# A change to a kernel

A Trainium2 kernel in Tile for eight cores. Each change is traced through the code before it is run; then its result is given, and at the end why.

## The inputs

From the reference program:

~~~python
D_MODEL = 2048
BATCH = 1
SEQ = 256
DEPTH = 1
DEC_BATCH = 1
DEC_SEQ = 256
PAST_LEN = 128
D_MIX = D_MODEL
W_RG = D_MIX // 2
RG_BLOCKS = 4
RG_BS = W_RG // RG_BLOCKS
RG_C = 8.0
CONV_W = 4
CONV_LEFT = 2
GLA_HEADS = 4
GLA_DV = (D_MIX - W_RG) // GLA_HEADS
GLA_DK = GLA_DV // 2
GK_RANK = 16
GATE_NORM = 16.0
CHUNK = 64
D_FF = 4 * D_MODEL
EPS = 1e-6
QK_W = GLA_HEADS * GLA_DK
V_W = GLA_HEADS * GLA_DV
P_IN = 2 * W_RG + 2 * QK_W + 2 * V_W + 2 * GK_RANK
kernel_name = 'hymba_style_rglru_gla_encoder'
_drawn_inputs = setup_float32
def setup_float32(seed: int = 0) -> dict:
    key = jax.random.key(0)
    ks = jax.random.split(key, 32)
    f32 = jnp.float32
    def nrm(k, shape, scale):
        return scale * jax.random.normal(k, shape, f32)
    def gain(k, n):
        return 1.0 + 0.05 * jax.random.normal(k, (DEPTH, n), f32)
    def lam(k):
        u = jax.random.uniform(k, (DEPTH, W_RG), f32, 0.9, 0.999)
        sg = u ** (1.0 / RG_C)
        return jnp.log(sg) - jnp.log1p(-sg)
    return {
        'x_prompt': jax.random.normal(ks[0], (BATCH, SEQ, D_MODEL), f32),
        'x_sample': jax.random.normal(ks[1], (DEC_BATCH, DEC_SEQ, D_MODEL), f32),
        'norm_mix_pre': gain(ks[2], D_MODEL),
        'w_in': nrm(ks[3], (DEPTH, D_MODEL, P_IN), D_MODEL ** -0.5),
        'rg_conv_w': nrm(ks[4], (DEPTH, CONV_W, W_RG), CONV_W ** -0.5),
        'rg_conv_b': nrm(ks[5], (DEPTH, W_RG), 0.02),
        'rg_a_w_fwd': nrm(ks[6], (DEPTH, RG_BLOCKS, RG_BS, RG_BS), RG_BS ** -0.5),
        'rg_a_b_fwd': nrm(ks[7], (DEPTH, W_RG), 0.02),
        'rg_i_w_fwd': nrm(ks[8], (DEPTH, RG_BLOCKS, RG_BS, RG_BS), RG_BS ** -0.5),
        'rg_i_b_fwd': nrm(ks[9], (DEPTH, W_RG), 0.02),
        'rg_lambda_fwd': lam(ks[10]),
        'rg_a_w_bwd': nrm(ks[11], (DEPTH, RG_BLOCKS, RG_BS, RG_BS), RG_BS ** -0.5),
        'rg_a_b_bwd': nrm(ks[12], (DEPTH, W_RG), 0.02),
        'rg_i_w_bwd': nrm(ks[13], (DEPTH, RG_BLOCKS, RG_BS, RG_BS), RG_BS ** -0.5),
        'rg_i_b_bwd': nrm(ks[14], (DEPTH, W_RG), 0.02),
        'rg_lambda_bwd': lam(ks[15]),
        'gla_gk_w_fwd': nrm(ks[16], (DEPTH, GK_RANK, QK_W), GK_RANK ** -0.5),
        'gla_gk_b_fwd': nrm(ks[17], (DEPTH, QK_W), 0.1),
        'gla_gk_w_bwd': nrm(ks[18], (DEPTH, GK_RANK, QK_W), GK_RANK ** -0.5),
        'gla_gk_b_bwd': nrm(ks[19], (DEPTH, QK_W), 0.1),
        'gla_norm': gain(ks[20], GLA_DV),
        'w_out': nrm(ks[21], (DEPTH, D_MIX, D_MODEL), D_MIX ** -0.5),
        'norm_mix_post': gain(ks[22], D_MODEL),
        'norm_ffn_pre': gain(ks[23], D_MODEL),
        'w_up': nrm(ks[24], (DEPTH, D_MODEL, D_FF), D_MODEL ** -0.5),
        'w_down': nrm(ks[25], (DEPTH, D_FF, D_MODEL), D_FF ** -0.5),
        'norm_ffn_post': gain(ks[26], D_MODEL),
    }
def setup_float32(seed=0):
    import zlib
    import numpy as np
    out = dict(_drawn_inputs(seed))
    spreads = {}
    factors = {'rg_a_b_fwd': 40.523,
     'rg_i_b_fwd': 23.885,
     'rg_a_b_bwd': 42.371,
     'rg_i_b_bwd': 21.993,
     'gla_gk_b_fwd': 3.536,
     'gla_gk_b_bwd': 3.623}
    for name, (base, spread) in spreads.items():
        noise = np.random.default_rng([zlib.crc32(name.encode()), seed]).standard_normal(out[name].shape)
        drawn = base * np.exp(spread * noise) if base else spread * noise
        out[name] = __import__('jax').numpy.asarray(drawn.astype(out[name].dtype))
    for name, factor in factors.items():
        out[name] = (out[name] * factor).astype(out[name].dtype)
    return out
def setup_inputs():
    return {k: jnp.asarray(v).astype(jnp.bfloat16) for k, v in setup_float32(0).items()}
~~~

## The kernel

This version passes the check below.

~~~python
import ml_dtypes
import numpy as np
import concourse.bass as bass
from concourse import mybir
F32 = mybir.dt.float32
BF = mybir.dt.bfloat16
ACT = mybir.ActivationFunctionType
OP = mybir.AluOpType
G8 = [list(range(8))]
D = 2048
EPS = 1e-6
NB = ("core_a", "core_b")
ALL = ("core_a", "core_b", "hbm")
def input_shard_spec():
    s = {
        "rg_conv_w": (None, None, NB),
        "rg_conv_b": (None, NB),
        "gla_gk_w_fwd": (None, None, NB),
        "gla_gk_w_bwd": (None, None, NB),
        "gla_gk_b_fwd": (None, NB),
        "gla_gk_b_bwd": (None, NB),
        "w_up": (None, None, ALL),
        "w_down": (None, ALL, None),
    }
    for d in ("fwd", "bwd"):
        s["rg_a_w_" + d] = (None, NB, None, None)
        s["rg_i_w_" + d] = (None, NB, None, None)
        s["rg_a_b_" + d] = (None, NB)
        s["rg_i_b_" + d] = (None, NB)
        s["rg_lambda_" + d] = (None, NB)
    return s
def _consts():
    ident = np.eye(128, dtype=np.float32)
    z = np.zeros((128, 136), np.float32)
    za = np.zeros((128, 132), np.float32)
    for p in range(128):
        r, t = p // 16, p % 16
        z[p, t * 8 + 7] = 1
        za[p, (r % 2) * 64 + t * 4 + 3] = 1
    mx = np.ones((128, 128), np.float32)
    my = np.zeros((128, 64), np.float32)
    for j in range(128):
        for i in range(128):
            if j // 64 == i // 64:
                mx[j, i] = 1.0 if i >= j else 0.0
        for i in range(64):
            my[j, i] = 1.0 if i <= j % 64 else 0.0
    i = np.arange(128)
    bs4 = (i[:, None] // 4 == i[None, :] // 4).astype(np.float32)
    bs8 = (i[:, None] // 8 == i[None, :] // 8).astype(np.float32)
    return np.concatenate([ident, mx, my, z, za, bs4, bs8], 1).astype(ml_dtypes.bfloat16)
def kernel(tc, ins, outs):
    nc = tc.nc
    V, S, P, T, Q = nc.vector, nc.scalar, nc.gpsimd, nc.tensor, nc.sync
    pid = nc.partition_id()
    n256 = (pid // 2) * 256
    n128 = (pid // 2) * 128
    s_id = pid & 1
    xs = [ins["x_prompt"], ins["x_sample"]]
    cm_d = nc.inline_tensor(_consts(), name="c_cm")
    ET = mybir.EngineType
    with tc.sbuf_pool(name="sb", bufs=1) as pool, tc.sbuf_pool(name="wk", bufs=2) as wk, \
            tc.psum_pool(name="pm", bufs=5) as pm, tc.psum_pool(name="pt", bufs=2) as pt, \
            tc.psum_pool(name="ps", bufs=1) as ps, \
            tc.manual_schedule(engines={ET.PE, ET.Activation, ET.DVE, ET.Pool, ET.SP}):
        def sb(shape, dt, name, tag=None):
            return pool.tile(shape, dt, name=name, tag=tag or name)
        def mm_tile():
            return pm.tile([128, 512], F32, name="mm")
        prm_r = [sb([12, 128], BF, "prm_r%d" % i) for i in range(2)]
        r0 = 0
        prm_ops = []
        def prow_load(ap, n):
            nonlocal r0
            prm_ops.append((r0, n, ap))
            r0 += n
            return r0 - n
        def rows(nm):
            return ins[nm][0].rearrange("(m c) -> m c", c=128)
        i_cw = prow_load(ins["rg_conv_w"][0].rearrange("j (m c) -> (j m) c", c=128), 8)
        i_cb = prow_load(rows("rg_conv_b"), 2)
        i_gkb, i_ab, i_lam = [], [], []
        for d in ("fwd", "bwd"):
            i_gkb.append(prow_load(rows("gla_gk_b_" + d), 1))
        for d in ("fwd", "bwd"):
            i_ab.append(prow_load(rows("rg_a_b_" + d), 2))
            prow_load(rows("rg_i_b_" + d), 2)
        for d in ("fwd", "bwd"):
            i_lam.append(prow_load(rows("rg_lambda_" + d), 2))
        assert r0 == 24
        idt = sb([128, 128], BF, "idt")
        P.dma_start(out=idt[:], in_=cm_d[:, 0:128])
        cmb = sb([128, 844], BF, "cmb")
        ident, maskX, maskY = idt[:], cmb[:, 128:256], cmb[:, 256:320]
        Z, ZA = cmb[:, 320:456], cmb[:, 456:588]
        w_in = ins["w_in"][0].rearrange("(k p) c -> p k c", p=128)
        def win(off, n, name, eng=Q, split=1):
            t = sb([128, 16, n], BF, name)
            for i in range(split):
                ks = slice(i * 16 // split, (i + 1) * 16 // split)
                eng.dma_start(out=t[:, ks], in_=w_in[:, ks, off])
            return t
        w_lr = win(slice(5120, 5152), 32, "w_lr", S)
        gkw = sb([32, 2, 128], BF, "gkw")
        V.memset(gkw[:], 0.0)
        prow = sb([16, 128], BF, "prow")
        P.dma_start(out=prow[:], in_=ins["norm_mix_pre"][0].rearrange("(r c) -> r c", c=128))
        P.dma_start(out=gkw[0:16, 0, :], in_=ins["gla_gk_w_fwd"][0])
        P.dma_start(out=gkw[16:32, 1, :], in_=ins["gla_gk_w_bwd"][0])
        for i, (a, n, ap) in enumerate(prm_ops):
            (S if i < 3 else P).dma_start(out=prm_r[a // 12][a % 12:a % 12 + n, :], in_=ap)
        rgw = [sb([128, 2, 256], BF, "rgw%d" % i) for i in range(4)]
        def load_rgw(i):
            nm = "rg_%s_w_%s" % (("a", "i")[i % 2], ("fwd", "bwd")[i // 2])
            Q.dma_start(out=rgw[i][:], in_=ins[nm][0, 0].rearrange("(k p) c -> p k c", p=128))
        x_sb = sb([128, 2, D], BF, "x_sb")
        def load_x(s):
            for a in range(2):
                Q.dma_start(out=x_sb[:, a, :], in_=xs[s][0, a * 128:(a + 1) * 128, :], cond=(s_id == s))
        load_x(0)
        load_x(1)
        w_rx = win(bass.ds(n256, 256), 256, "w_rx", S, 2)
        prow2 = sb([18, 128], BF, "prow2")
        Q.dma_start(out=prow2[0:16, :], in_=rows("norm_ffn_pre"))
        Q.dma_start(out=prow2[16:18, :], in_=rows("gla_norm"))
        w_qk = sb([128, 2, 16, 128], BF, "w_q")
        Q.dma_start(out=w_qk[:, 0], in_=w_in[:, :, bass.ds(n128 + 2048, 128)])
        for i in range(4):
            load_rgw(i)
        w_gt = win(bass.ds(n256 + 1024, 256), 256, "w_gt", Q, 2)
        Q.dma_start(out=w_qk[:, 1], in_=w_in[:, :, bass.ds(n128 + 2560, 128)])
        w_q, w_k = w_qk[:, 0], w_qk[:, 1]
        w_g = win(bass.ds(n256 + 4096, 256), 256, "w_g")
        w_v = win(bass.ds(n256 + 3072, 256), 256, "w_v")
        Q.dma_start(out=cmb[:, 128:844], in_=cm_d[:, 128:844])
        wpost = sb([128, 512], BF, "wpost")
        def load_wpost(j):
            Q.dma_start(out=wpost[j::4], in_=ins["norm_mix_post"][0:1, j * 512:(j + 1) * 512].to_broadcast([32, 512]))
        wfin = sb([128, 256], BF, "wfin")
        def load_wfin(j):
            Q.dma_start(out=wfin[j::8], in_=ins["norm_ffn_post"][0:1, j * 256:(j + 1) * 256].to_broadcast([16, 256]))
        xres = sb([128, 2, 512], BF, "xres")
        for s in range(2):
            Q.dma_start(out=xres[s * 64:s * 64 + 64, :, :],
                        in_=xs[s][0, bass.ds(pid * 32, 32), :].rearrange("(h t) (j f) -> (t j) h f", h=2, j=4))
            load_wpost(2 * s)
            load_wpost(2 * s + 1)
        w_o = sb([128, 4, D], BF, "w_o")
        wod = ins["w_out"][0]
        for h in range(2):
            Q.dma_start(out=w_o[:, 2 * h:2 * h + 2, :],
                        in_=wod[bass.ds(n256 + 1024 * h, 256), :].rearrange("(k p) c -> p k c", p=128))
        w_u = sb([128, 16, 1024], BF, "w_u")
        wud = ins["w_up"][0].rearrange("(k p) c -> p k c", p=128)
        def load_wu(eng, c):
            eng.dma_start(out=w_u[:, :, c * 256:(c + 1) * 256], in_=wud[:, :, c * 256:(c + 1) * 256])
        for c in range(2):
            load_wu(Q, c)
            for j in range(4):
                load_wfin(4 * c + j)
        epsb = sb([128, 1], F32, "epsb")
        V.memset(epsb[:], EPS)
        oneb = sb([128, 1], F32, "oneb")
        V.memset(oneb[:], 16.0 + 2.0 ** -19)
        dum = sb([128, 1], F32, "dum")
        S.activation(dum[:], epsb[:], ACT.Abs_reciprocal_sqrt)
        onesf = sb([128, 128], F32, "onesf")
        V.memset(onesf[:], 1.0)
        onesb = sb([128, 128], BF, "onesb")
        V.memset(onesb[:], 1.0)
        ones1 = sb([128, 256], F32, "ones1")
        V.memset(ones1[:], 1.0)
        PC = sb([128, 2, 257], F32, "PC")
        V.memset(PC[:, :, 0:1], 0.0)
        xp = sb([128, 2, 259], BF, "xp")
        V.memset(xp[:, :, 0:2], 0.0)
        V.memset(xp[:, :, 258:259], 0.0)
        warm = wk.tile([128, D], BF, name="part")
        V.memset(warm[:, 0:512], 0.0)
        pw = mm_tile()
        def warm_up(n):
            for _ in range(n):
                T.matmul(pw[:], warm[:, 0:128], warm[:, 0:512], start=True, stop=True)
        warm_up(4)
        identf = sb([128, 128], F32, "identf")
        V.tensor_copy(identf[:], ident)
        wpT = sb([128, 16], F32, "wpT")
        t0 = ps.tile([128, 16], BF, name="small")
        T.transpose(t0[:], prow[:], ident[0:16, 0:16])
        V.tensor_copy(wpT[:], t0[:])
        warm_up(4)
        xT = sb([128, 16, 256], BF, "xT")
        ss = sb([128, 4], F32, "ss")
        tps = [pm.tile([128, 4, 2, 128], BF, name="mm") for _ in range(4)]
        pl = pt.tile([32, 256], F32, name="tp")
        def squares(a, i):
            junk = wk.tile([128, D], BF, name="part")
            S.activation(junk[:, 0:1024], x_sb[:, a, i * 1024:(i + 1) * 1024], ACT.Square,
                         accum_out=ss[:, 2 * i + a:2 * i + a + 1])
        for a in range(2):
            ts = slice(a * 128, (a + 1) * 128)
            for g in range(4):
                for k in range(4):
                    kk = g * 4 + k
                    T.transpose(tps[g][:, k, a, :], x_sb[:, a, kk * 128:(kk + 1) * 128], ident)
                if g == 3:
                    for k in range(4):
                        kk = g * 4 + k
                        S.activation(xT[:, kk, ts], tps[g][:, k, a, :], ACT.Copy, scale=wpT[:, kk:kk + 1])
                else:
                    V.tensor_tensor(xT[:, g * 4:g * 4 + 4, ts], tps[g][:, :, a, :],
                                    wpT[:, g * 4:g * 4 + 4].unsqueeze(2).to_broadcast([128, 4, 128]), OP.mult)
            if a == 0:
                squares(0, 0)
        for a in range(2):
            ts = slice(a * 128, (a + 1) * 128)
            for k in range(16):
                T.matmul(pl[:, ts], w_lr[:, k, :], xT[:, k, ts], start=(k == 0), stop=(k == 15))
        squares(0, 1)
        squares(1, 0)
        junk = wk.tile([128, D], BF, name="part")
        xh = x_sb[:, 1, 1024:2048]
        V.tensor_tensor_reduce(junk[:, 0:1024], xh, xh, 1.0, 0.0, OP.mult, OP.add, ss[:, 3:4])
        V.tensor_tensor(ss[:, 0:2], ss[:, 0:2], ss[:, 2:4], OP.add)
        rt = sb([128, 2], F32, "rt")
        S.activation(rt[:], ss[:, 0:2], ACT.Abs_reciprocal_sqrt, bias=epsb[:], scale=1.0 / D)
        S.activation(dum[:], epsb[:], ACT.Exp)
        def proj(w, m0, m, ps_out):
            for k in range(16):
                T.matmul(ps_out, w[:, k, m0:m0 + m], xT[:, k, :], start=(k == 0), stop=(k == 15))
        def half(m):
            return slice(m * 256, (m + 1) * 256)
        px = [mm_tile() for _ in range(2)]
        prm = sb([128, 24], F32, "prm")
        def prm_load(i):
            t1 = ps.tile([128, 12], BF, name="small")
            T.transpose(t1[:], prm_r[i][:], ident[0:12, 0:12])
            V.tensor_copy(prm[:, i * 12:i * 12 + 12], t1[:])
        prm_load(0)
        dg = sb([128, 2, 128], F32, "dg")
        rbp = ps.tile([128, 256], F32, name="small")
        for a in range(2):
            V.tensor_scalar(dg[:, a, :], identf[:], rt[:, a:a + 1], None, OP.mult)
        for kb in range(2):
            for m in range(2):
                for k in range(kb * 8, kb * 8 + 8):
                    T.matmul(px[m][:, 0:256], w_rx[:, k, m * 128:(m + 1) * 128], xT[:, k, :], start=(k == 0), stop=(k == 15))
                if kb == 1 and m == 0:
                    for a in range(2):
                        T.matmul(rbp[:, a * 128:(a + 1) * 128], onesf[:], dg[:, a, :], start=True, stop=True)
                    rb = sb([128, 256], F32, "rb")
                    V.tensor_copy(rb[:], rbp[:])
        lrT = sb([32, 256], BF, "lrT")
        V.tensor_tensor(lrT[:], pl[:], rb[0:32, :], OP.mult)
        for m in range(2):
            V.tensor_tensor(xp[:, m, 2:258], px[m][:, 0:256], rb[:], OP.mult)
        cdg = sb([128, 8, 128], BF, "cdg")
        for i in range(8):
            V.tensor_scalar(cdg[:, i, :], ident, prm[:, i_cw + i:i_cw + i + 1], None, OP.mult)
        prm_load(1)
        hb_ = sb([128, 8], F32, "hb_")
        V.tensor_scalar(hb_[:], prm[:, i_ab[0]:i_ab[0] + 8], 0.5, None, OP.mult)
        pg = mm_tile()
        for d in range(2):
            T.matmul(pg[:, half(d)], gkw[:, d, :], lrT[:], start=True, stop=True)
        yb = sb([128, 516], F32, "yb")
        ya = sb([128, 516], F32, "ya")
        for d in range(2):
            V.tensor_scalar(yb[:, half(d)], pg[:, half(d)], prm[:, i_gkb[d]:i_gkb[d] + 1], None, OP.add)
        V.tensor_copy(yb[:, 512:516], prm[:, i_lam[0]:i_lam[0] + 4])
        S.activation(ya[:], yb[:], ACT.Abs)
        S.activation(ya[:], ya[:], ACT.Exp, scale=-1.0)
        S.activation(ya[:], ya[:], ACT.Ln, bias=1.0)
        S.activation(dum[:], epsb[:], ACT.Exp)
        pq = mm_tile()
        proj(w_q, 0, 128, pq[:, 0:256])
        pc = mm_tile()
        xc = sb([128, 2, 256], BF, "xc")
        for m in range(2):
            for j in range(4):
                T.matmul(pc[:, half(m)], cdg[:, j * 2 + m, :], xp[:, m, j:j + 256], start=(j == 0), stop=(j == 3))
        qk = sb([128, 2, 256], F32, "qk")
        V.scalar_tensor_tensor(qk[:, 0, :], pq[:, 0:256], 128 ** -0.5, rb[:], OP.mult, OP.mult)
        for m in range(2):
            V.tensor_scalar(xc[:, m, :], pc[:, half(m)], prm[:, i_cb + m:i_cb + m + 1], None, OP.add)
        V.scalar_tensor_tensor(yb[:], yb[:], 0.0, ya[:], OP.min, OP.subtract)
        hc = sb([128, 4], F32, "hc")
        V.tensor_scalar(hc[:], yb[:, 512:516], 4.0, None, OP.mult)
        for d in range(2):
            V.tensor_tensor_scan(PC[:, d, 1:257], ones1[:], yb[:, half(d)], 0.0, OP.mult, OP.add)
        Rr = sb([128, 2, 2, 128], F32, "Rr")
        refs = PC[:, :, 64:193:128].unsqueeze(3).to_broadcast([128, 2, 2, 128])
        P.tensor_tensor(Rr[:, 0], PC[:, 0, 1:257].rearrange("p (b t) -> p b t", b=2), refs[:, 0], OP.subtract)
        P.tensor_tensor(Rr[:, 1], refs[:, 1], PC[:, 1, 0:256].rearrange("p (b t) -> p b t", b=2), OP.subtract)
        cx = sb([128, 2, 2], F32, "cx")
        V.tensor_tensor(cx[:], PC[:, :, 128:193:64], PC[:, :, 64:129:64], OP.subtract)
        gz = sb([128, 2, 256], BF, "gz")
        gw = sb([128, 2, 256], BF, "gw")
        pgt0 = mm_tile()
        proj(w_gt, 0, 128, pgt0[:, 0:256])
        V.scalar_tensor_tensor(gz[:, 0, :], pgt0[:, 0:256], -1.0, rb[:], OP.mult, OP.mult)
        rg_all = sb([128, 12, 256], F32, "rg_all")
        a_t, rs_t, ix_t = rg_all[:, 0:4], rg_all[:, 4:8], rg_all[:, 8:12]
        ths = []
        th_all = sb([128, 4, 2, 256], F32, "th_all", tag="hall0")
        for c in range(4):
            d, m = c // 2, c % 2
            pr = mm_tile()
            th = th_all[:, c]
            for g in range(2):
                for k in range(2):
                    T.matmul(pr[:, half(g)], rgw[d * 2 + g][:, k, m * 128:(m + 1) * 128], xc[:, k, :],
                             start=(k == 0), stop=(k == 1))
            for g in range(2):
                S.activation(th[:, g, :], pr[:, half(g)], ACT.Tanh, scale=0.5,
                             bias=hb_[:, d * 4 + g * 2 + m:d * 4 + g * 2 + m + 1])
            ths.append(th)
            V.scalar_tensor_tensor(ix_t[:, c], th[:, 1, :], 1.0, xc[:, m, :], OP.add, OP.mult)
        for c in range(4):
            S.activation(a_t[:, c], ths[c][:, 0, :], ACT.Exp, scale=hc[:, c:c + 1], bias=hc[:, c:c + 1])
            P.tensor_tensor(rs_t[:, c], a_t[:, c], a_t[:, c], OP.mult)
        pgt1 = mm_tile()
        proj(w_gt, 128, 128, pgt1[:, 0:256])
        V.scalar_tensor_tensor(gz[:, 1, :], pgt1[:, 0:256], -1.0, rb[:], OP.mult, OP.mult)
        V.tensor_tensor(gw[:], gz[:], gz[:], OP.mult)
        V.tensor_scalar(gw[:], gw[:], 0.044715, 1.0, OP.mult, OP.add)
        V.tensor_tensor(gw[:], gw[:], gz[:], OP.mult)
        EF_t = sb([128, 2, 2, 256], F32, "EF", tag="hall0")
        EF = [EF_t[:, i] for i in range(2)]
        FF = [sb([128, 2, 256], BF, "FF%d" % i) for i in range(2)]
        FX = [[sb([128, 128], BF, "FX%d%d" % (i, d)) for d in range(2)] for i in range(2)]
        for i in range(2):
            S.activation(EF[i], Rr[:].rearrange("p d b t -> p d (b t)"), ACT.Exp, scale=(1.0 - 2 * i) / 16)
        S.activation(cx[:], cx[:], ACT.Exp, scale=1.0 / 16)
        def factors(i, eng):
            eng.tensor_tensor(FF[i][:], qk[:, i, :].unsqueeze(1).to_broadcast([128, 2, 256]), EF[i], OP.mult)
            for d in range(2):
                blk = 1 - d if i == 0 else d
                eng.tensor_scalar(FX[i][d][:], FF[i][:, d, blk * 128:blk * 128 + 128], cx[:, d, blk:blk + 1], None, OP.mult)
        factors(0, P)
        S.activation(gw[:], gw[:], ACT.Tanh, scale=-0.7978845608028654)
        sz = sb([128, 2, 256], BF, "sz")
        st = sb([128, 2, 256], BF, "st")
        psgs = []
        for m in range(2):
            psg = mm_tile()
            proj(w_g, m * 128, 128, psg[:, 0:256])
            psgs.append(psg)
        V.tensor_tensor(sz[:, 0, :], psgs[0][:, 0:256], rb[:], OP.mult)
        S.activation(st[:, 0, :], sz[:, 0, :], ACT.Tanh, scale=0.5)
        for c in range(4):
            V.scalar_tensor_tensor(ix_t[:, c], rs_t[:, c], 1.0, ix_t[:, c], OP.subtract, OP.mult)
        V.scalar_tensor_tensor(gw[:], gw[:], 1.0, gz[:], OP.add, OP.mult)
        V.tensor_tensor(sz[:, 1, :], psgs[1][:, 0:256], rb[:], OP.mult)
        S.activation(st[:, 1, :], sz[:, 1, :], ACT.Tanh, scale=0.5)
        S.activation(dum[:], epsb[:], ACT.Abs_reciprocal_sqrt)
        for m in range(2):
            S.activation(rs_t[:, m::2], rs_t[:, m::2], ACT.Abs_reciprocal_sqrt, scale=-16.0, bias=oneb[:])
        bsum = sb([128, 128], F32, "bsum")
        V.tensor_copy(bsum[:], cmb[:, 588:716])
        bsum8 = sb([128, 128], F32, "bsum8")
        V.tensor_copy(bsum8[:], cmb[:, 716:844])
        prm2 = sb([128, 18], F32, "prm2")
        t2_ = ps.tile([128, 18], BF, name="small")
        T.transpose(t2_[:], prow2[:], ident[0:18, 0:18])
        V.tensor_copy(prm2[:], t2_[:])
        wfT = prm2[:, 0:16]
        gnh = sb([128, 2], F32, "gnh")
        V.tensor_scalar(gnh[:], prm2[:, 16:18], 0.5, None, OP.mult)
        pk = mm_tile()
        proj(w_k, 0, 128, pk[:, 0:256])
        V.scalar_tensor_tensor(st[:], st[:], 1.0, sz[:], OP.add, OP.mult)
        V.tensor_tensor(qk[:, 1, :], pk[:, 0:256], rb[:], OP.mult)
        factors(1, V)
        A = [sb([128, 256], BF, "A%d" % j) for j in range(2)]
        mm = lambda o, l, r: T.matmul(o, l, r, start=True, stop=True)
        def scores(blk):
            qF, kF, qB, kB = [FF[i][:, d, blk * 128:(blk + 1) * 128] for d, i in ((0, 0), (0, 1), (1, 0), (1, 1))]
            pa = pt.tile([128, 192], F32, name="tp")
            mm(pa[:, 64:128], kF, qF[:, 64:128])
            mm(pa[0:64, 0:64], kF[:, 0:64], qF[:, 0:64])
            mm(pa[64:128, 0:64], kB[:, 64:128], qB[:, 0:64])
            mm(pa[0:64, 128:192], kB[:, 0:64], qB[:, 0:64])
            mm(pa[64:128, 128:192], kB[:, 64:128], qB[:, 64:128])
            t2 = wk.tile([128, 64], BF, name="t2")
            dst = A[blk][:, blk * 128:(blk + 1) * 128]
            V.tensor_tensor(dst, pa[:, 0:128], maskX, OP.mult)
            V.tensor_tensor(t2[:], pa[:, 128:192], maskY, OP.mult)
            for h in range(2):
                dq = A[blk][h * 64:h * 64 + 64, blk * 128 + h * 64:blk * 128 + h * 64 + 64]
                V.tensor_tensor(dq, dq, t2[h * 64:h * 64 + 64, :], OP.add)
        vt = sb([128, 2, 256], BF, "vt")
        def vproj(a):
            pv = mm_tile()
            for k in range(16):
                T.matmul(pv[:, 0:256], xT[:, k, a * 128:(a + 1) * 128], w_v[:, k, :], start=(k == 0), stop=(k == 15))
            S.activation(vt[:, a, :], pv[:, 0:256], ACT.Copy, scale=rt[:, a:a + 1])
        us = {}
        def rg_u(d, m):
            c = d * 2 + m
            us[d, m] = wk.tile([128, 256], F32, name="u_", bufs=4)
            P.tensor_tensor(us[d, m][:], ix_t[:, c], rs_t[:, c], OP.mult)
        def rg_scan(m):
            for d in range(2):
                u, a_ = us[d, m], a_t[:, d * 2 + m]
                if d == 0:
                    V.tensor_tensor_scan(u[:], a_, u[:], 0.0, OP.mult, OP.add)
                else:
                    V.tensor_tensor_scan(u[:, ::-1], a_[:, ::-1], u[:, ::-1], 0.0, OP.mult, OP.add)
            hm = wk.tile([128, 256], F32, name="hsum")
            V.tensor_tensor(hm[:], us[0, m][:], us[1, m][:], OP.add)
            return hm
        mixT = sb([128, 4, 2, 8, 16], BF, "mixT")
        def tok(ap):
            return ap.rearrange("p (s h t) -> p s h t", s=8, h=2)
        def mix(i):
            return mixT[:, i, :, :, :].rearrange("p h s t -> p s h t")
        for m in range(2):
            for d in range(2):
                rg_u(d, m)
        vproj(0)
        hm0 = rg_scan(0)
        scores(0)
        scores(1)
        for d in range(2):
            j, i = (0, 1) if d == 0 else (1, 0)
            pa = mm_tile()
            T.matmul(pa[:, 0:128], FX[1][d][:], FX[0][d][:], start=True, stop=True)
            S.copy(A[j][:, i * 128:(i + 1) * 128], pa[:, 0:128])
        vproj(1)
        V.tensor_tensor(mix(0), tok(hm0[:]), tok(gw[:, 0, :]), OP.mult)
        hm1 = rg_scan(1)
        V.tensor_tensor(mix(1), tok(hm1[:]), tok(gw[:, 1, :]), OP.mult)
        po = mm_tile()
        for m in range(2):
            for j in range(2):
                T.matmul(po[:, half(m)], vt[:, j, m * 128:(m + 1) * 128], A[j][:], start=(j == 0), stop=(j == 1))
        osq = sb([128, 2, 256], BF, "osq")
        S.activation(osq[:], po[:].rearrange("p (m t) -> p m t", m=2), ACT.Square)
        pcsA = [mm_tile() for _ in range(4)] + [pt.tile([128, 256], F32, name="tp")]
        def wout(pcs, h, ks, c):
            lo, hi = ((0, 512), (512, 1024), (1024, 1536), (1536, 1792), (1792, 2048))[c]
            for k in ks:
                T.matmul(pcs[c][:, 0:hi - lo], mixT[:, k, h, :, :].rearrange("p s t -> p (s t)"),
                         w_o[:, k, lo:hi], start=(k == 0), stop=(k == 3))
        for c in range(5):
            wout(pcsA, 0, (0,), c)
        pss = ps.tile([128, 256], F32, name="small")
        for m in range(2):
            T.matmul(pss[:], onesb[:], osq[:, m, :], start=(m == 0), stop=(m == 1))
        ro = sb([128, 256], F32, "ro")
        S.activation(ro[:], pss[:], ACT.Abs_reciprocal_sqrt, scale=1.0 / 256, bias=epsb[:])
        for c in range(5):
            wout(pcsA, 0, (1,), c)
        og = sb([128, 2, 256], F32, "og")
        for m in range(2):
            V.scalar_tensor_tensor(og[:, m, :], po[:, half(m)], gnh[:, m:m + 1], st[:, m, :], OP.mult, OP.mult)
        for m in range(2):
            V.tensor_tensor(mix(2 + m), tok(og[:, m, :]), tok(ro[:]), OP.mult)
        w_d = [sb([128, 8, 512], BF, "w_d%d" % c, tag=("w_gt", "w_g", "w_v", "xT")[c]) for c in range(4)]
        wdd = ins["w_down"][0].rearrange("(k p) c -> p k c", p=128)
        def load_wd(eng, c):
            eng.dma_start(out=w_d[c][:], in_=wdd[:, :, c * 512:(c + 1) * 512])
        x1 = sb([128, 4, 256], F32, "x1")
        e2 = sb([128, 4], F32, "e2")
        hall = [sb([128, 4096], BF, "hall%d" % h, tag=("hall0", "rg_all")[h]) for h in range(2)]
        rcvm_t = sb([128, 2, D], BF, "rcvm", tag="w_q")
        uT = sb([128, 8, 2, 256], BF, "uT", tag="x_sb")
        def evac(i, out, in_):
            if i % 2:
                S.copy(out, in_)
            else:
                V.tensor_copy(out, in_)
        def a2a(cc, rcv, part, sem):
            return cc.remote_dma_broadcast_einops(rcv, part, remote_sem=sem,
                                                  rearrange="R (S t) f -> S (R t) f", sizes={"t": 16})
        pieces = ((0, 1), (1, 1), (2, 2))
        def hpiece(h, i):
            q0, nq = pieces[i]
            return hall[h][:, q0 * 1024:(q0 + nq) * 1024].rearrange("p (r f) -> p r f", r=8)
        def keep_warm(n, rhs):
            pw = mm_tile()
            for _ in range(n):
                T.matmul(pw[:], ident, rhs, start=True, stop=True)
        with tc.collective(replica_groups=G8, shared_outs=[rcvm_t[:], hall[0][:], hall[1][:]], sems=10) as cc:
            sems = list(cc.sems)
            pmx = {}
            def mid_sel(h, js):
                if h not in pmx:
                    pmx[h] = pt.tile([128, 512], F32, name="tp")
                for j in js:
                    T.matmul(pmx[h][:], ZA[:, 3 - j:131 - j], rcvm_t[:, h, j * 512:(j + 1) * 512],
                             start=(j == 0), stop=(j == 3))
            def finish_mid(h):
                s1 = wk.tile([128, 1], F32, name="s1")
                jk = wk.tile([128, 512], BF, name="jk")
                S.activation(jk[:], pmx[h][:], ACT.Square, accum_out=s1[:])
                tm = wk.tile([128, 512], F32, name="tm")
                V.tensor_tensor(tm[:], pmx[h][:], wpost[:], OP.mult)
                yield
                pst = ps.tile([128, 1], F32, name="small")
                T.matmul(pst[:], bsum[:], s1[:], start=True, stop=True)
                r1 = wk.tile([128, 1], F32, name="r1")
                S.activation(r1[:], pst[:], ACT.Abs_reciprocal_sqrt, scale=1.0 / D, bias=epsb[:])
                x1b = wk.tile([128, 512], BF, name="x1b")
                hT = sb([128, 4, 4, 32], BF, "hT%d" % h)
                incs = []
                def xpart(i):
                    q0, nq = pieces[i]
                    cs = slice(q0 * 128, (q0 + nq) * 128)
                    V.scalar_tensor_tensor(x1b[:, cs], tm[:, cs], r1[:], xres[:, h, cs], OP.mult, OP.add)
                xpart(0)
                xpart(1)
                yield
                for i, (q0, nq) in enumerate(pieces):
                    tp = pt.tile([128, 2, 128], BF, name="tp")
                    for q in range(nq):
                        T.transpose(tp[:, q, :], x1b[:, (q0 + q) * 128:(q0 + q + 1) * 128], ident)
                    V.tensor_tensor(hT[:, q0:q0 + nq].rearrange("p q j s -> p q j s"),
                                    tp[:, 0:nq].rearrange("p q (s j) -> p q j s", j=4),
                                    wfT.rearrange("p (j q) -> p q j", j=4)[:, q0:q0 + nq].unsqueeze(3)
                                    .to_broadcast([128, nq, 4, 32]), OP.mult)
                    incs.append(cc.remote_dma_broadcast_einops(
                        hpiece(h, i), hT[:, q0:q0 + nq].rearrange("p q j s -> p (q j s)"),
                        remote_sem=sems[4 + 3 * h + i], repeat="R p f -> S p R f"))
                    if i == 0:
                        xpart(2)
                    yield
                x1h = sb([128, 512], F32, "x1h%d" % h, tag=("qk", "Rr")[h])
                V.scalar_tensor_tensor(x1h[:], tm[:], r1[:], xres[:, h, :], OP.mult, OP.add)
                for s in range(2):
                    for c in range(2):
                        Q.dma_start(out=x1[c::2, h * 2 + s, :], in_=x1h[s * 64:s * 64 + 64, c * 256:(c + 1) * 256])
                yield
                for i in range(3):
                    cc.wait_inc(sems[4 + 3 * h + i], incs[i], acquire=[hpiece(h, i)])
                yield
            def stat_mid():
                s2 = wk.tile([128, 4], F32, name="s2")
                jk = wk.tile([128, 512], BF, name="jk")
                for b in range(4):
                    S.activation(jk[:, 0:256], x1[:, b, :], ACT.Square, accum_out=s2[:, b:b + 1])
                    if b == 1:
                        yield
                yield
                pst2 = ps.tile([128, 4], F32, name="small")
                T.matmul(pst2[:], bsum8[:], s2[:], start=True, stop=True)
                ms = wk.tile([128, 4], F32, name="ms")
                V.tensor_scalar(ms[:], pst2[:], 1.0 / D, EPS, OP.mult, OP.add)
                V.tensor_tensor(ms[:], ms[:], ms[:], OP.mult)
                V.tensor_scalar(e2[:], ms[:], EPS, None, OP.mult)
            fin0 = finish_mid(0)
            part = wk.tile([128, D], BF, name="part")
            incA = []
            cutsA = ((0, 1024), (1024, 1536), (1536, 2048))
            for c in range(5):
                wout(pcsA, 0, (2, 3), c)
                lo, hi = ((0, 512), (512, 1024), (1024, 1536), (1536, 1792), (1792, 2048))[c]
                evac((0, 1, 0, 0, 1)[c], part[:, lo:hi], pcsA[c][:, 0:hi - lo])
                if c in (1, 2, 4):
                    i = len(incA)
                    cs = slice(*cutsA[i])
                    incA.append(a2a(cc, rcvm_t[:, 0, cs], part[:, cs], sems[i]))
            for i in range(3):
                cc.wait_inc(sems[i], incA[i], acquire=[rcvm_t[:, 0, cutsA[i][0]:cutsA[i][1]]])
            partB = wk.tile([128, D], BF, name="part")
            def fillB():
                for c in range(4):
                    pcs = mm_tile()
                    for k in range(4):
                        T.matmul(pcs[:], mixT[:, k, 1, :, :].rearrange("p s t -> p (s t)"),
                                 w_o[:, k, c * 512:(c + 1) * 512], start=(k == 0), stop=(k == 3))
                        if k == 3:
                            evac(0 if c == 0 else 1, partB[:, c * 512:(c + 1) * 512], pcs[:])
                        yield
            fB = fillB()
            def fill(n):
                k = 0
                for _ in fB:
                    k += 1
                    if k == n:
                        return
                keep_warm(n - k, w_o[:, 0, 0:512])
            fill(8)
            mid_sel(0, range(4))
            next(fin0)
            fill(2)
            next(fin0)
            fill(2)
            next(fin0)
            fill(2)
            next(fin0)
            fill(2)
            next(fin0)
            incB = a2a(cc, rcvm_t[:, 1], partB[:], sems[3])
            load_wu(P, 2)
            load_wu(P, 3)
            next(fin0)
            cc.wait_inc(sems[3], incB, acquire=[rcvm_t[:, 1]])
            next(fin0, None)
            def up(pu, h, f, i):
                q0, nq = pieces[i]
                hp = hpiece(h, i)
                for q in range(nq):
                    for j in range(4):
                        T.matmul(pu[:, 0:256], w_u[:, j * 4 + q0 + q, f * 128:(f + 1) * 128],
                                 hp[:, :, q * 128 + j * 32:q * 128 + j * 32 + 32].rearrange("p r (s t) -> p s r t", s=2),
                                 start=(q0 + q + j == 0), stop=(q0 + q + j == 6))
            def up_out(pu, h, f):
                rl = wk.tile([128, 256], F32, name="rl")
                S.activation(rl, pu[:, 0:256], ACT.Relu)
                V.tensor_tensor(uT[:, f, h, :], rl, rl, OP.mult)
            fin1 = finish_mid(1)
            stm = stat_mid()
            pus = [mm_tile() for _ in range(4)]
            fill(3)
            for i in range(2):
                for f in range(4):
                    up(pus[f], 0, f, i)
            mid_sel(1, range(4))
            next(fin1)
            for f in range(4):
                up(pus[f], 0, f, 2)
                up_out(pus[f], 0, f)
                next(fin1)
            next(fin1)
            next(fin1)
            for c in range(4):
                load_wd(P, c)
            for h in range(2):
                if h == 1:
                    next(fin1, None)
                for f in range(4 if h == 0 else 0, 8):
                    pu = mm_tile()
                    for i in range(3):
                        up(pu, h, f, i)
                    up_out(pu, h, f)
                    if h == 1 and f > 4:
                        next(stm, None)
        rcvd_t = [sb([128, 2, D], BF, "rcvd%d" % h, tag=("w_rx", "w_q")[h]) for h in range(2)]
        yall = sb([128, 4, 8, 256], BF, "yall", tag="w_o")
        with tc.collective(replica_groups=G8, shared_outs=[rcvd_t[0][:], rcvd_t[1][:], yall[:]], sems=13) as cc:
            sems = list(cc.sems)
            waits = {}
            pfs = {}
            outd = [outs[i][0].rearrange("(r h t) (j f) -> h (t j) r f", h=2, t=16, j=8) for i in range(2)]
            def down(h, s, hooks):
                part = wk.tile([128, D], BF, name="part")
                b = h * 2 + s
                last = b == 3
                rcv = rcvd_t[h][:, s]
                waits[b] = []
                cuts = ((0, 512), (512, 1024), (1024, 1536), (1536, 1792), (1792, 2048)) if last else \
                    ((0, 512), (512, 1024), (1024, 1536), (1536, 2048))
                sent = 0
                for c, (lo, hi) in enumerate(cuts):
                    pd = mm_tile()
                    for k in range(8):
                        T.matmul(pd[:, 0:hi - lo], uT[:, k, h, s * 128:(s + 1) * 128],
                                 w_d[lo // 512][:, k, lo % 512:lo % 512 + hi - lo], start=(k == 0), stop=(k == 7))
                        if k == 6:
                            for fn in hooks.get(c + 0.5, ()):
                                fn()
                    evac((0, 1, 1, 0, 1)[c] if last else c, part[:, lo:hi], pd[:, 0:hi - lo])
                    if last and c in (1, 3, 4):
                        sem = sems[3 + (1, 3, 4).index(c)]
                        cs = slice(sent, hi)
                        waits[b].append((sem, a2a(cc, rcv[:, cs], part[:, cs], sem), rcv[:, cs]))
                        sent = hi
                    elif not last and c == 3:
                        rv = rcv.rearrange("p (r f) -> p r f", r=8)
                        waits[b].append((sems[b], cc.remote_dma_broadcast_einops(
                            rv, part[:], remote_sem=sems[b],
                            rearrange="R (S t) (j f) -> S (t j) R f", sizes={"t": 16, "j": 8}), rcv))
                    for fn in hooks.get(c, ()):
                        fn()
            def reduce_(b):
                for sem, n_, ap in waits[b]:
                    cc.wait_inc(sem, n_, acquire=[ap])
                rcv = rcvd_t[b // 2][:, b % 2]
                if b == 3:
                    pf = pt.tile([128, 256], F32, name="tp")
                    for j in range(8):
                        T.matmul(pf[:], Z[:, 7 - j:135 - j], rcv[:, j * 256:(j + 1) * 256], start=(j == 0), stop=(j == 7))
                        if j == 3:
                            keep_warm(3, w_d[0][:, 0, :])
                    f_ = pf[:]
                else:
                    ta, tb = [wk.tile([128, 512], F32, name="tm") for _ in range(2)]
                    V.tensor_tensor(ta[:], rcv[:, 0:512], rcv[:, 512:1024], OP.add)
                    V.tensor_tensor(tb[:], rcv[:, 1024:1536], rcv[:, 1536:2048], OP.add)
                    V.tensor_tensor(ta[:], ta[:], tb[:], OP.add)
                    fs = wk.tile([128, 256], F32, name="rl")
                    V.tensor_tensor(fs[:], ta[:, 0:256], ta[:, 256:512], OP.add)
                    f_ = fs[:]
                s1 = wk.tile([128, 1], F32, name="s1")
                jk = wk.tile([128, 512], BF, name="jk")
                S.activation(jk[:, 0:256], f_, ACT.Square, accum_out=s1[:])
                tmf = wk.tile([128, 256], F32, name="tmf")
                V.tensor_tensor(tmf[:], f_, wfin[:], OP.mult)
                pfs[b] = s1, tmf
            def norm(b):
                s1, tmf = pfs[b]
                pst = ps.tile([128, 1], F32, name="small")
                T.matmul(pst[:], bsum8[:], s1[:], start=True, stop=True)
                r1 = wk.tile([128, 1], F32, name="r1")
                S.activation(r1[:], pst[:], ACT.Abs_reciprocal_sqrt, scale=1.0 / D, bias=e2[:, b:b + 1])
                y = wk.tile([128, 256], BF, name="y")
                V.scalar_tensor_tensor(y[:], tmf[:], r1[:], x1[:, b, :], OP.mult, OP.add)
                pfs[b] = y
            def send(b):
                y = pfs[b]
                n_ = 4 if b == 3 else 1
                pfs[b] = []
                for i in range(n_):
                    rw = slice(i * 128 // n_, (i + 1) * 128 // n_)
                    dst = yall[rw, b]
                    pfs[b].append((sems[6 + b + i], cc.remote_dma_broadcast_einops(
                        dst, y[rw, :], remote_sem=sems[6 + b + i], repeat="R p f -> S p R f"), dst, rw))
            def store(b, engs=(Q, S)):
                for i, (sem, n_, dst, rw) in enumerate(pfs[b]):
                    cc.wait_inc(sem, n_, acquire=[dst])
                    engs[i % 2].dma_start(out=outd[b % 2][b // 2][rw], in_=dst)
            L = lambda fn, b: (lambda: fn(b))
            down(0, 0, {})
            down(0, 1, {1: [L(reduce_, 0)], 2: [L(norm, 0)]})
            send(0)
            down(1, 0, {1: [L(reduce_, 1), L(store, 0)], 2: [L(norm, 1)]})
            send(1)
            down(1, 1, {0: [L(reduce_, 2)], 1.5: [L(store, 1)], 2.5: [L(norm, 2), L(send, 2)]})
            store(2, (S, S))
            reduce_(3)
            norm(3)
            send(3)
            store(3)
~~~

## The check

Each version is built for the chip and then run in the instruction-level simulator with its race detector on. The run must end, and the outputs must be finite and agree with the reference within bounds. A version can fail by a data race, a semaphore race, a deadlock, NaN or inf, wrong values, a read of memory that it has not written, or a refusal by the build. The simulator fills memory that was never written with NaN and refuses most reads of bytes that still belong to an earlier tile. Tile gives a tile its slot at its first write; tiles of one tag take their slots in the order in which the code first writes them, while other ready work may be reordered; a deadlock over slots is found when the kernel is built.

## Change 1, to the kernel above

~~~diff
--- before.py
+++ after.py
@@ -241,6 +241,9 @@
         rbp = ps.tile([128, 256], F32, name="small")
         for a in range(2):
             V.tensor_scalar(dg[:, a, :], identf[:], rt[:, a:a + 1], None, OP.mult)
+        cdg = sb([128, 8, 128], BF, "cdg")
+        for i in range(8):
+            V.tensor_scalar(cdg[:, i, :], ident, prm[:, i_cw + i:i_cw + i + 1], None, OP.mult)
         for kb in range(2):
             for m in range(2):
                 for k in range(kb * 8, kb * 8 + 8):
@@ -252,14 +255,8 @@
                     V.tensor_copy(rb[:], rbp[:])
         lrT = sb([32, 256], BF, "lrT")
         V.tensor_tensor(lrT[:], pl[:], rb[0:32, :], OP.mult)
-        for m in range(2):
-            V.tensor_tensor(xp[:, m, 2:258], px[m][:, 0:256], rb[:], OP.mult)
-        cdg = sb([128, 8, 128], BF, "cdg")
-        for i in range(8):
-            V.tensor_scalar(cdg[:, i, :], ident, prm[:, i_cw + i:i_cw + i + 1], None, OP.mult)
+        V.tensor_tensor(xp[:, 0, 2:258], px[0][:, 0:256], rb[:], OP.mult)
         prm_load(1)
-        hb_ = sb([128, 8], F32, "hb_")
-        V.tensor_scalar(hb_[:], prm[:, i_ab[0]:i_ab[0] + 8], 0.5, None, OP.mult)
         pg = mm_tile()
         for d in range(2):
             T.matmul(pg[:, half(d)], gkw[:, d, :], lrT[:], start=True, stop=True)
@@ -269,6 +266,9 @@
             V.tensor_scalar(yb[:, half(d)], pg[:, half(d)], prm[:, i_gkb[d]:i_gkb[d] + 1], None, OP.add)
         V.tensor_copy(yb[:, 512:516], prm[:, i_lam[0]:i_lam[0] + 4])
         S.activation(ya[:], yb[:], ACT.Abs)
+        V.tensor_tensor(xp[:, 1, 2:258], px[1][:, 0:256], rb[:], OP.mult)
+        hb_ = sb([128, 8], F32, "hb_")
+        V.tensor_scalar(hb_[:], prm[:, i_ab[0]:i_ab[0] + 8], 0.5, None, OP.mult)
         S.activation(ya[:], ya[:], ACT.Exp, scale=-1.0)
         S.activation(ya[:], ya[:], ACT.Ln, bias=1.0)
         S.activation(dum[:], epsb[:], ACT.Exp)
@@ -390,11 +390,14 @@
                 dq = A[blk][h * 64:h * 64 + 64, blk * 128 + h * 64:blk * 128 + h * 64 + 64]
                 V.tensor_tensor(dq, dq, t2[h * 64:h * 64 + 64, :], OP.add)
         vt = sb([128, 2, 256], BF, "vt")
-        def vproj(a):
-            pv = mm_tile()
-            for k in range(16):
-                T.matmul(pv[:, 0:256], xT[:, k, a * 128:(a + 1) * 128], w_v[:, k, :], start=(k == 0), stop=(k == 15))
-            S.activation(vt[:, a, :], pv[:, 0:256], ACT.Copy, scale=rt[:, a:a + 1])
+        def vproj(a, n=1):
+            w = 256 // n
+            for i in range(n):
+                pv = mm_tile()
+                for k in range(16):
+                    T.matmul(pv[:, 0:w], xT[:, k, a * 128:(a + 1) * 128], w_v[:, k, i * w:(i + 1) * w],
+                             start=(k == 0), stop=(k == 15))
+                S.activation(vt[:, a, i * w:(i + 1) * w], pv[:, 0:w], ACT.Copy, scale=rt[:, a:a + 1])
         us = {}
         def rg_u(d, m):
             c = d * 2 + m
@@ -427,24 +430,26 @@
             pa = mm_tile()
             T.matmul(pa[:, 0:128], FX[1][d][:], FX[0][d][:], start=True, stop=True)
             S.copy(A[j][:, i * 128:(i + 1) * 128], pa[:, 0:128])
-        vproj(1)
+        vproj(1, 2)
         V.tensor_tensor(mix(0), tok(hm0[:]), tok(gw[:, 0, :]), OP.mult)
         hm1 = rg_scan(1)
         V.tensor_tensor(mix(1), tok(hm1[:]), tok(gw[:, 1, :]), OP.mult)
-        po = mm_tile()
-        for m in range(2):
-            for j in range(2):
-                T.matmul(po[:, half(m)], vt[:, j, m * 128:(m + 1) * 128], A[j][:], start=(j == 0), stop=(j == 1))
-        osq = sb([128, 2, 256], BF, "osq")
-        S.activation(osq[:], po[:].rearrange("p (m t) -> p m t", m=2), ACT.Square)
+        po_t = [mm_tile(), pt.tile([128, 256], F32, name="tp")]
         pcsA = [mm_tile() for _ in range(4)] + [pt.tile([128, 256], F32, name="tp")]
         def wout(pcs, h, ks, c):
             lo, hi = ((0, 512), (512, 1024), (1024, 1536), (1536, 1792), (1792, 2048))[c]
             for k in ks:
                 T.matmul(pcs[c][:, 0:hi - lo], mixT[:, k, h, :, :].rearrange("p s t -> p (s t)"),
                          w_o[:, k, lo:hi], start=(k == 0), stop=(k == 3))
-        for c in range(5):
-            wout(pcsA, 0, (0,), c)
+        osq = sb([128, 2, 256], BF, "osq")
+        po = []
+        for m in range(2):
+            po.append(po_t[m])
+            for j in range(2):
+                T.matmul(po[m][:, 0:256], vt[:, j, m * 128:(m + 1) * 128], A[j][:], start=(j == 0), stop=(j == 1))
+            S.activation(osq[:, m, :], po[m][:, 0:256], ACT.Square)
+            for c in range(3 * m, 3 + 2 * m):
+                wout(pcsA, 0, (0,), c)
         pss = ps.tile([128, 256], F32, name="small")
         for m in range(2):
             T.matmul(pss[:], onesb[:], osq[:, m, :], start=(m == 0), stop=(m == 1))
@@ -454,7 +459,7 @@
             wout(pcsA, 0, (1,), c)
         og = sb([128, 2, 256], F32, "og")
         for m in range(2):
-            V.scalar_tensor_tensor(og[:, m, :], po[:, half(m)], gnh[:, m:m + 1], st[:, m, :], OP.mult, OP.mult)
+            V.scalar_tensor_tensor(og[:, m, :], po[m][:, 0:256], gnh[:, m:m + 1], st[:, m, :], OP.mult, OP.mult)
         for m in range(2):
             V.tensor_tensor(mix(2 + m), tok(og[:, m, :]), tok(ro[:]), OP.mult)
         w_d = [sb([128, 8, 512], BF, "w_d%d" % c, tag=("w_gt", "w_g", "w_v", "xT")[c]) for c in range(4)]
@@ -482,24 +487,27 @@
             pw = mm_tile()
             for _ in range(n):
                 T.matmul(pw[:], ident, rhs, start=True, stop=True)
-        with tc.collective(replica_groups=G8, shared_outs=[rcvm_t[:], hall[0][:], hall[1][:]], sems=10) as cc:
+        with tc.collective(replica_groups=G8, shared_outs=[rcvm_t[:], hall[0][:], hall[1][:]], sems=11) as cc:
             sems = list(cc.sems)
             pmx = {}
             def mid_sel(h, js):
                 if h not in pmx:
-                    pmx[h] = pt.tile([128, 512], F32, name="tp")
+                    pmx[h] = [pt.tile([128, 256], F32, name="tp") for _ in range(2)]
                 for j in js:
-                    T.matmul(pmx[h][:], ZA[:, 3 - j:131 - j], rcvm_t[:, h, j * 512:(j + 1) * 512],
-                             start=(j == 0), stop=(j == 3))
+                    for i in range(2):
+                        T.matmul(pmx[h][i][:], ZA[:, 3 - j:131 - j], rcvm_t[:, h, j * 512 + i * 256:j * 512 + i * 256 + 256],
+                                 start=(j == 0), stop=(j == 3))
             def finish_mid(h):
-                s1 = wk.tile([128, 1], F32, name="s1")
+                s1 = wk.tile([128, 2], F32, name="s1m")
                 jk = wk.tile([128, 512], BF, name="jk")
-                S.activation(jk[:], pmx[h][:], ACT.Square, accum_out=s1[:])
                 tm = wk.tile([128, 512], F32, name="tm")
-                V.tensor_tensor(tm[:], pmx[h][:], wpost[:], OP.mult)
+                for i in range(2):
+                    S.activation(jk[:, half(i)], pmx[h][i][:], ACT.Square, accum_out=s1[:, i:i + 1])
+                    V.tensor_tensor(tm[:, half(i)], pmx[h][i][:], wpost[:, half(i)], OP.mult)
                 yield
                 pst = ps.tile([128, 1], F32, name="small")
-                T.matmul(pst[:], bsum[:], s1[:], start=True, stop=True)
+                for i in range(2):
+                    T.matmul(pst[:], bsum[:], s1[:, i:i + 1], start=(i == 0), stop=(i == 1))
                 r1 = wk.tile([128, 1], F32, name="r1")
                 S.activation(r1[:], pst[:], ACT.Abs_reciprocal_sqrt, scale=1.0 / D, bias=epsb[:])
                 x1b = wk.tile([128, 512], BF, name="x1b")
@@ -522,7 +530,7 @@
                                     .to_broadcast([128, nq, 4, 32]), OP.mult)
                     incs.append(cc.remote_dma_broadcast_einops(
                         hpiece(h, i), hT[:, q0:q0 + nq].rearrange("p q j s -> p (q j s)"),
-                        remote_sem=sems[4 + 3 * h + i], repeat="R p f -> S p R f"))
+                        remote_sem=sems[5 + 3 * h + i], repeat="R p f -> S p R f"))
                     if i == 0:
                         xpart(2)
                     yield
@@ -533,7 +541,7 @@
                         Q.dma_start(out=x1[c::2, h * 2 + s, :], in_=x1h[s * 64:s * 64 + 64, c * 256:(c + 1) * 256])
                 yield
                 for i in range(3):
-                    cc.wait_inc(sems[4 + 3 * h + i], incs[i], acquire=[hpiece(h, i)])
+                    cc.wait_inc(sems[5 + 3 * h + i], incs[i], acquire=[hpiece(h, i)])
                 yield
             def stat_mid():
                 s2 = wk.tile([128, 4], F32, name="s2")
@@ -552,16 +560,16 @@
             fin0 = finish_mid(0)
             part = wk.tile([128, D], BF, name="part")
             incA = []
-            cutsA = ((0, 1024), (1024, 1536), (1536, 2048))
+            cutsA = ((0, 512), (512, 1024), (1024, 1536), (1536, 2048))
             for c in range(5):
                 wout(pcsA, 0, (2, 3), c)
                 lo, hi = ((0, 512), (512, 1024), (1024, 1536), (1536, 1792), (1792, 2048))[c]
                 evac((0, 1, 0, 0, 1)[c], part[:, lo:hi], pcsA[c][:, 0:hi - lo])
-                if c in (1, 2, 4):
+                if c != 3:
                     i = len(incA)
                     cs = slice(*cutsA[i])
                     incA.append(a2a(cc, rcvm_t[:, 0, cs], part[:, cs], sems[i]))
-            for i in range(3):
+            for i in range(4):
                 cc.wait_inc(sems[i], incA[i], acquire=[rcvm_t[:, 0, cutsA[i][0]:cutsA[i][1]]])
             partB = wk.tile([128, D], BF, name="part")
             def fillB():
@@ -581,8 +589,11 @@
                     if k == n:
                         return
                 keep_warm(n - k, w_o[:, 0, 0:512])
-            fill(8)
-            mid_sel(0, range(4))
+            fill(6)
+            mid_sel(0, (0, 1))
+            mid_sel(0, (2, 3))
+            next(fin0)
+            fill(3)
             next(fin0)
             fill(2)
             next(fin0)
@@ -590,13 +601,11 @@
             next(fin0)
             fill(2)
             next(fin0)
-            fill(2)
-            next(fin0)
-            incB = a2a(cc, rcvm_t[:, 1], partB[:], sems[3])
+            incB = a2a(cc, rcvm_t[:, 1], partB[:], sems[4])
             load_wu(P, 2)
             load_wu(P, 3)
             next(fin0)
-            cc.wait_inc(sems[3], incB, acquire=[rcvm_t[:, 1]])
+            cc.wait_inc(sems[4], incB, acquire=[rcvm_t[:, 1]])
             next(fin0, None)
             def up(pu, h, f, i):
                 q0, nq = pieces[i]
~~~

### Trace

1. The diff in order.
- `cdg` moves before the `px` matmuls, and its scalars are `prm[:, i_cw + i]`.
- `xp` row 0 stays in place. `xp` row 1 and `hb_` move after the `Abs` activation.
- `vproj(a, n=1)` splits columns by `n`, and `vproj(1, 2)` uses two mm tiles.
- `po` becomes `po_t`, one mm tile and one pt tile, with `osq` and `wout` interleaved.
- `og` reads `po[m][:, 0:256]`.
- `sems=11`. `pmx[h]` becomes two pt tiles, and `s1` becomes `[128, 2]` under the name `s1m`.
- The fin semaphores become `5 + 3 * h + i`, `cutsA` has four cuts, and incB uses `sems[4]`.
- The fill schedule changes: `fill(8)` becomes `fill(6)`, a `fill(3)` is added, and one `fill(2)` goes.

2. Is `prm` ready for the early `cdg`? `i_cw` is 0, so `cdg` reads columns 0 to 7. `prm_load(0)` writes columns 0 to 11 and still stands before `dg`. `ident` is `idt`, loaded early. Each `V.tensor_scalar` has SBUF operands, as before. This closes.

3. `hb_` reads `prm[:, i_ab[0]:i_ab[0] + 8]`. The row counts are 8 + 2 + 1 + 1 = 12, so `i_ab[0]` is 12 and the columns are 12 to 19. `prm_load(1)` writes 12 to 23 and precedes `hb_`. The first reader of `hb_` is the later Tanh. `xp` row 1 is written before the `pc` matmuls that read it. The slot of `px[1]` is held slightly longer. Five mm slots serve `px` (two) and `pg`, and the next tile `pq` comes after the moved read. This closes.

4. `vproj(1, 2)`: w is 128, and i = 0 and 1 write `vt[:, 1, 0:128]` and `vt[:, 1, 128:256]` from `w_v` columns of the same range. The PSUM tile's columns 0 to 127 are accumulated from k = 0 (start) to k = 15 (stop). `vt` is complete before `po`.

5. Can `po_t` starve the pools? First writes are `po_t[0]` (mm), `pcsA[0..2]` (mm), `po_t[1]` (pt), `pcsA[3]` (mm), `pcsA[4]` (pt). That makes five mm slots and two pt slots, equal to `bufs=5` and `bufs=2`. Earlier holders (`pv`, `pa`) have readers already issued. `po_t` frees after `og`, which needs only `ro`, `gnh` and `st`. `ro` comes through `ps`, and no new mm or pt tile is needed for it. For m = 0 the range is 0..2 and for m = 1 it is 3..4, so `wout` with k = 0 starts every chunk once. Each `po` half has its own bank and its group runs j = 0 start, j = 1 stop. No cycle appears.

6. The first all-to-all: c = 0, 1, 2, 4 gives i = 0, 1, 2, 3, with cuts 0:512, 512:1024, 1024:1536, 1536:2048. At c = 4 columns 1536:1792 were evacuated at c = 3, so the last send is fully written. Semaphores: A uses 0 to 3, B uses 4, fin uses 5 to 7 for h = 0 and 8 to 10 for h = 1. That is eleven, matching `sems=11`, with no sharing.

7. `mid_sel(0, (0, 1))` then `(2, 3)`: the two tiles are made on the first call and kept in `pmx`. Start is at j = 0, stop at j = 3, each half in its own bank, so the Trainium skill's warning that a second `first_mm` clears another group in the same bank does not bite. The pt slots come from `pcsA[4]` (evacuated at c = 4) and `po_t[1]` (read by `og`). Do the transposes' `tp` tiles get slots? Both `pmx` halves are read by Square and by the `tm` product before the first yield, so they do. `s1m` columns 0 and 1 are both written by `accum_out`, and the two matmuls into `pst` add them. This is sound. For h = 1 the previous `tp` readers are all issued by then.

8. The fill counts. `fillB` runs c in 0..3 and k in 0..3 with one `yield` per trip, so it has 16 steps. Step s covers c = (s-1)//4 and k = (s-1)%4. The evacuation `evac(..., partB[:, c * 512:(c + 1) * 512], pcs[:])` happens only at k = 3, on steps 4, 8, 12 and 16, just before that step's yield. `fill(n)` advances exactly n steps. Previously the steps before incB were 8 + 2 + 2 + 2 + 2 = 16. Now the order is `fill(6)`, both `mid_sel` calls, next, `fill(3)`, next, `fill(2)`, next, `fill(2)`, next, `fill(2)`, next, incB.

9. Are there three or four `fill(2)` calls left? The old block has four. The first stands as context, the second lies on the line between the hunks (old 589, new 600, since the hunk ends at new 599 and the next begins at 601), the third is context in the second hunk, and the fourth is removed. So three remain, and the total is 6 + 3 + 2 + 2 + 2 = 15. The five `next(fin0)` calls before incB are unchanged in number.

10. By hand: after `fill(6)` the generator is at c = 1, k = 1. After `fill(3)` it has done 9 steps, c = 2, k = 0. Then 11, 13 and 15. Step 15 is c = 3, k = 2. The matmul with stop and the evacuation of columns 1536:2048 belong to step 16, which has not run when `incB = a2a(cc, rcvm_t[:, 1], partB[:], sems[4])` is traced.

11. Does anything else write `partB[:, 1536:2048]` first? Only the `fillB` evacuations name `partB`. Step 16 runs in the later `fill(3)` before `up`, followed by `keep_warm(2)`. That write follows the send in the code, so Tile can at most make it wait for the send's read. Tile derives order from the code's order and cannot move a producer ahead of a reader.

12. What bytes does the send meet? `part` and `partB` share the tag `part` with two slots. The earlier tiles are `warm` (0:512) and four `junk` tiles (0:1024), then `part`, the only one to reach 1536:2048. By alternation the order is warm 0, junk 1, 0, 1, 0, part 1, partB 0. Slot 0 columns 1536:2048 were then never written. In the other slot they would be an earlier tile's bytes. Either way the DMA source reads bytes that `partB` never wrote.

13. The rest: `mid_sel(1)` would take j = 3 from that unfilled range, and NaN could spread, but the send's read comes first. No race, semaphore reuse or slot cycle was found in steps 2 to 7. The short count is certain on every schedule, being fixed when the program is traced. The forecast is a refused read of unwritten memory at the incB send.

Verdict before the run: it reads memory that it has not written, or goes out of bounds (chance of passing: 3 in 100).

### Result

The version read memory that it had not written, or went out of bounds.

~~~text
concourse.bass_interp.WorkerFailure: Worker process crashed during simulation: 1 (exit code 1), 2 (exit code 1), 3 (exit code 1), 4 (exit code 1), 5 (exit code 1), 6 (exit code 1), 7 (exit code 1), 8 (exit code 1)
Worker 1 raised RuntimeError: Attempt to read data for sbuf tensor part_794 (id: 103) accessed memory that's partially uninitialized
(The other workers' errors are in this exception's `raised`, and on stderr.)
~~~

## Trying a fix

Steps 8 to 10 found it: 15 filler steps precede `incB`, so `partB[:, 1536:2048]` is unwritten when sent, the message's partially uninitialized `part_794`. A sixteenth step is owed. `fill(4)` restores it there and keeps the shorter `fill(6)` before `mid_sel`.

~~~diff
--- before.py
+++ after.py
@@ -594,5 +594,5 @@
             mid_sel(0, (2, 3))
             next(fin0)
-            fill(3)
+            fill(4)
             next(fin0)
             fill(2)
~~~

The counts become 6 + 4 + 2 + 2 + 2 = 16, so all four chunks of `partB` are evacuated before the send. The later `fill(3)` then only runs three `keep_warm` matmuls, as in the kernel before the change. No tile or semaphore is added. What remains is a fault hidden behind the refused read, in the split `pmx` tiles or the renumbered semaphores; steps 5 to 7 hold, so the risk is small. Chance of passing: 93 in 100.

The patched version passed the check.

The run confirms that a sixteenth step before `incB` suffices; the patched version was not run on a chip. The patch cures the fault: all of `partB` is written before the send. It gives up no part of the change; `fill(7)`, or `fill(3)` for a `fill(2)` before `incB`, would also complete the count. In the forecast, "steps 5 to 7 hold" is too wide: step 5 errs in saying that `og` needs `ro`.

## Why change 1 failed

The rule that decides is the check's own: most reads, this send's among them, must meet bytes that their tile has written. Tile takes the order of accesses to the same bytes from the code's order, so a write that stands behind the send cannot serve it. Before the change `fill(8)` and four `fill(2)` made 16 steps ahead of `incB`, exactly what the last evacuation needs, with none to spare.

A chip would be harmed too: the code sends whatever SBUF holds in those columns to every core, and `mid_sel(1, range(4))` sums them into `pmx[1]`, which `finish_mid(1)` scales and adds to the residual `xres`. Not run on a chip.

The trace in hindsight. The forecast was right, by the real cause. Steps 8 to 10 decided it.

Step 5 is false in saying that `og` needs `ro`: `og` is made from `po`, `gnh` and `st` alone, and `ro` enters only in the products into `mix(2 + m)`. So `po_t` waits for less than the step says, and its finding of no cycle stands. Step 12's count of four `junk` tiles is right: `squares` is called three times and one `junk` serves `tensor_tensor_reduce`.

The spread through `mid_sel(1)` in step 13 was not reached, as the run stopped at the read. The failing result by itself tests the closings of steps 2 to 7 only in part; the patched version keeps those lines, and the check accepted them together.

To carry over. When the calls that advance a generator are redistributed, add up all their arguments before the first consumer and compare with the step on which the last write happens.
